# Gated attention layer followed by a chunked RWKV layer and final norm

A Trainium2 kernel in Tile, and a series of changes to it. Each change is traced through the code, then its result is given.

An even layer (attention plus gated MLP) and an odd RWKV layer run over 1024 tokens, most projections as fp32r matmuls on operands split into a high and a low tile. The odd layer's recurrence works on 16 chunks of 64 tokens: PE makes chunk products in PSUM, Activation and DVE evacuate them, Pool masks and decays, and DMAs pass blocks through DRAM tiles such as `MA_d`, `XT_d` and `Y_d`. The strings `SCAN_START`, `SCAN_STEP` and `SCAN_END` list the steps; `start` runs once, `step` six times for b = 0 to 5, and `end` handles the last two blocks, with c = 2b throughout. Large tiles come from 34 shared `s4` slots, part of them held as rings, and from small tags such as `UV` with three slots. Waits are derived from the order in which the code accesses each tile, and a tile receives its slot at its first write.

## The inputs

The reference program's inputs, by name, type and shape:

~~~text
x: float32 [1, 1024, 1024]
ln_even: float32 [1, 1024]
w_in_even: float32 [1, 1024, 3584]
gm_norm: float32 [1, 4, 128]
gm_ws: float32 [1, 4, 128, 128]
gm_b: float32 [1, 4, 128]
w_out_even: float32 [1, 1024, 1024]
ln_odd: float32 [1, 1024]
rw_mu: float32 [1, 6, 1024]
rw_wr: float32 [1, 1024, 1024]
rw_wk: float32 [1, 1024, 1024]
rw_wv: float32 [1, 1024, 1024]
rw_wg: float32 [1, 1024, 1024]
rw_w0: float32 [1, 1024]
rw_w1: float32 [1, 1024, 64]
rw_w2: float32 [1, 64, 1024]
rw_a0: float32 [1, 1024]
rw_a1: float32 [1, 1024, 64]
rw_a2: float32 [1, 64, 1024]
rw_kk: float32 [1, 1024]
rw_ka: float32 [1, 1024]
rw_rk: float32 [1, 16, 64]
rw_lnw: float32 [1, 1024]
rw_lnb: float32 [1, 1024]
rw_wo: float32 [1, 1024, 1024]
final_norm: float32 [1024]
~~~

## The kernel

This version passes the check below. Parts that the changes do not touch are left out, as marked.

~~~python
import math
from contextlib import ExitStack
import concourse.bass as bass
import concourse.tile as tile
from concourse import mybir
from concourse._compat import with_exitstack
F32 = mybir.dt.float32
F32R = mybir.dt.float32r
I32 = mybir.dt.int32
AF = mybir.ActivationFunctionType
OP = mybir.AluOpType
AX = mybir.AxisListType
S = 1024
D = 1024
P = 128
KT = D // P
NB = S // P
CB = 256
GW = 512
HD = 64
NHD = 16
NC = 16
CH = 64
EPS = 1e-6
BIG = 1e30
C0 = math.exp(-0.5)
MAN = {mybir.EngineType.PE, mybir.EngineType.DVE, mybir.EngineType.Activation}
ENG = {mybir.EngineType.PE, mybir.EngineType.DVE, mybir.EngineType.Activation, mybir.EngineType.Pool}
N4 = 34
LQ = 3
SQ = 5
GELU0 = math.sqrt(2.0 / math.pi)
GELU1 = 0.044715 * GELU0
NY = 4
NA = 6
NT = 4
XD = 6
GR = 9
FT = ((("BK", 3), ("BK", 3), ("BK", 3)), (("Nt", 1), ("tm", 1), ("FX", 1)), (("UV", 3), ("UV", 3), ("UV", 3)))
N2 = 7
EVEN_PLAN = (
    "q0 k0 h0 z2 h1 q1 h2 k1 h3 va0 s0 h4 u0 h5 z3 h6 z0 h7 va1 s1 u1 z1")
SCAN_START = (
    "g4 L2 g4 L4 L3 g7 al0 al1 sM0 ip0 wx2 g2 sc0 L7 g2 sc1 dec0 L9 uv0 ld2 g3 wx3 sc2 g2 wx4 sc3 dec1 g2 lM0 T0 "
    "ld3 L6 g4 mA0 mY0 ia0 L5 g2 al2 wx5 g2 sc4 T1 ld4 g3 al3 sM1 ie0 sc5 dec2 g3 wx6 ib8 sc6 g2 sc7 dec3 uv1 T2 "
    "zs0 g3 ic0 g4 wx7 mA1 mY1 ip1 lM1 lX0 keep0 g4 T3 g5 L8 mx0 xl0 V0 uv2 ma0 g2 wx8 xl1 ia1 mA2 g2 xl2 mb0 ie1 "
    "W0 ld5 mA3 g2 xl3 ib3")
SCAN_STEP = (
    "U0 al0 ib2 st0 al1 Y0 uv1 keep1 mA0 mA1 W1 sM0 sc0 ib3 ld6 U1 sc1 g1 mY0 mY1 ic0 st1 dec0 lM0 Y1 g1 W2 keep2 "
    "ip0 lX0 gx1 uv2 sc2 Yd0 T0 g1 sc3 ia0 ld7 mx0 ma0 dec1 ie0 g2 mb0 g2 T1 g2 ib3 gl2")
SCAN_END = (
    "Lr1 S0 Fl0 U0 ib2 g1 Fm0 Lr5 Lr2 st0 Y0 keep1 mY0 mY1 g1 W1 ib3 Lr6 uv1 Lr7 Ls5 U1 ic0 Ls2 gx1 lX0 Ls7 st1 "
    "Sb0 Y1 Ls1 Ls6 Fv0 W2 keep2 Fl1 mx0 g4 ma0 g2 mb0 Yd0 Lr0 g2 Pl1 U2 Fm1 Fy0 st2 Fv1 Lr4 Lr3 Fy1 Y2 W3 Ls0 "
    "Ft0 Ls3 U3 Fs0 Y3 R3 Ft1 Pl0 Ls4 Fl2 Fl3 Fm2 Pl7 Fm3 Fv2 Pl3 Fs1 p5 p3 Fy2 Fv3 p4 Fy3 p2 p5 p27 Fl4 S1 Ft2 "
    "Pl4 p2 Pl2 Fl5 Fs2 Pl6 p6 Fm4 Yd1 p5 Fm5 Fv4 Fy4 Ft3 p11 p16 Fs3 Fv5 Fy5 p3 p2 Pn1 Ft4 Pn0 Fs4 p4 p21 Fl7 "
    "Fl6 Fm6 Fm7 Pl5 Fv6 Ft5 p12 p2 Fs5 Fy6 Fv7 p30 Fy7 Po1 Pn2 Pn4 p13 Po2 Ft6 Fs6 Pn3 p14 Ft7 Po0 Po4 p13 Fs7 "
    "p3 p27 Pn5 Pn6 p26 Po6 Po5 Pn7 Po3 Po7")
def order(text):
    for tok in text.split():
        name = tok.rstrip("0123456789")
        yield name, int(tok[len(name):])
def bc(ap, n, p=P):
    return bass.AP(tensor=ap.tensor, offset=ap.offset, ap=[[0, p], [1, n]])
class Ctx:
    def s4(self, shape, dtype, name):
        return self.p4.tile(shape, dtype, name=name, tag="s4", bufs=N4)
    def s2(self, shape, dtype, name):
        return self.p2.tile(shape, dtype, name=name, tag="s2", bufs=N2)
    def bA(self, shape, name):
        return self.ps.tile(shape, F32, name=name, tag="bA", bufs=3)
    def bB(self, shape, name):
        return self.ps.tile(shape, F32, name=name, tag="bB", bufs=1)
    def bC(self, shape, name):
        return self.ps.tile(shape, F32, name=name, tag="bC", bufs=2)
    def bD(self, shape, name):
        return self.ps.tile(shape, F32, name=name, tag="bD", bufs=1)
def split(g, raw, shape, name, sub):
    nc = g.nc
    hi, lo = g.s4(shape, F32R, name + "h"), g.s4(shape, F32R, name + "l")
    nc.scalar.activation(hi, raw, AF.Copy)
    sub.tensor_tensor(lo, raw, hi.bitcast(F32), OP.subtract)
    return hi, lo
def load_half(g, w, c0, i):
    raw = g.s4([P, 4, CB], F32, "wraw")
    g.nc.sync.dma_start(raw, w[i * 512:(i + 1) * 512, c0:c0 + CB].rearrange("(k p) c -> p k c", p=P))
    return raw
def split_wk(g, raws, sub=None):
    return [split(g, raw, [P, 4, CB], "w", sub or (g.nc.vector if i else g.nc.gpsimd)) for i, raw in enumerate(raws)]
def wk(t):
    return (lambda k: t[k // 4][0][:, k % 4, :]), (lambda k: t[k // 4][1][:, k % 4, :])
def load_wk(g, w, c0, sub=None):
    return wk(split_wk(g, [load_half(g, w, c0, i) for i in range(2)], sub))
def load_m(g, w, c0, i):
    raw = g.s4([P, KT, P], F32, "wraw")
    g.nc.sync.dma_start(raw, w[:, c0 + i * P:c0 + (i + 1) * P].rearrange("(k p) c -> p k c", p=P))
    return raw
def split_wm(g, raws, sub=None):
    return [split(g, raw, [P, KT, P], "w", sub or (g.nc.vector if i else g.nc.gpsimd)) for i, raw in enumerate(raws)]
def wm(t):
    return (lambda k, m: t[m][0][:, k, :]), (lambda k, m: t[m][1][:, k, :])
def load_wm(g, w, c0):
    return wm(split_wm(g, [load_m(g, w, c0, i) for i in range(2)]))
def mm3(nc, ps, ah, al, bh, bl):
    n = 0
    for k in range(KT):
        for a, b in ((ah, bh), (ah, bl), (al, bh)):
            nc.tensor.matmul(ps, a(k), b(k), start=(n == 0), stop=(n == 3 * KT - 1))
            n += 1
def token_major(g, x, w, evac, fs=(0, 1)):
    tokens_major(g, x, ((w, evac),), fs)
def tokens_major(g, x, parts, fs=(0, 1), ahead=lambda b, i: None):
    ps = [None] * len(parts)
    for b in range(4 * fs[0], 4 * fs[-1] + 4):
        sl = slice((b % 4) * P, (b % 4 + 1) * P)
        for i, ((wh, wl), evac) in enumerate(parts):
# ... lines 116 to 120 left out
            if b % 2:
                evac(b // 2, ps[i])
def chan_major(g, x, w, evac, fs=(0, 1)):
    wh, wl = w
    for f in fs:
# ... lines 126 to 130 left out
def rstd(g, ss, scale, eps, n):
    nc = g.nc
    v = g.sm.tile([P, n], F32, name=f"rv{n}")
    nc.vector.tensor_scalar(v, ss, scale, eps, op0=OP.mult, op1=OP.add)
    s = g.sm.tile([P, n], F32, name=f"rs{n}")
    nc.scalar.activation(s, v, AF.Sqrt)
    r = g.sm.tile([P, n], F32, name=f"rr{n}")
    nc.vector.reciprocal(r, s)
    t = g.sm.tile([P, n], F32, name=f"rt{n}")
# ... lines 140 to 144 left out
def norm_T(g, xts, xn_of, gain, dst, junk=None):
    nc = g.nc
    n = len(xts)
    ss = g.sm.tile([P, n], F32, name=f"ss{n}")
# ... lines 149 to 161 left out
def even_layer(g, a):
    nc, tc = g.nc, g.tc
    x = a["x"][0]
    W = a["w_in_even"][0]
    hh = {(kk, f): g.s4([P, 2, 512], F32R, "hh") for f in range(2) for kk in range(4)}
    hl = {(kk, f): g.s4([P, 2, 512], F32R, "hl") for f in range(2) for kk in range(4)}
    X = (hh, hl)
    lnb = g.s4([P, D], F32, "lnb")
    junk = g.s4([P, D], F32, "junk")
    xt = [g.s4([P, D], F32, "xt") for _ in range(NB)]
    def load_x(b0, b1):
        for b in range(b0, b1):
            nc.sync.dma_start(xt[b], x[b * P:(b + 1) * P, :])
    rs = {}
    def stat(b):
        ss = g.sm.tile([P, 1], F32, name="ss")
        nc.scalar.activation(junk, xt[b], AF.Square, accum_out=ss)
        return lambda: rs.update({b: rstd(g, ss, 1.0 / D, EPS, 1)})
    def scale(b, n=1):
        for i in range(n):
            sl = slice(i * D // n, (i + 1) * D // n)
            nc.vector.scalar_tensor_tensor(xt[b][:, sl], xt[b][:, sl], rs[b], lnb[:, sl], op0=OP.mult, op1=OP.mult)
    def transposed(b, qs=(0, 1)):
        sl = slice((b % 4) * P, (b % 4 + 1) * P)
        for q in qs:
            pt = g.bC([P, 4, P], "pt")
            for k in range(4):
                nc.tensor.transpose(pt[:, k, :], xt[b][:, (4 * q + k) * P:(4 * q + k + 1) * P], g.ident)
            for i in range(2):
                h = hh[2 * q + i, b // 4][:, :, sl]
                src = pt[:, 2 * i:2 * i + 2, :]
                nc.scalar.activation(h, src, AF.Copy)
                nc.vector.tensor_tensor(hl[2 * q + i, b // 4][:, :, sl], src, h.bitcast(F32), OP.subtract)
    def ev_v(c):
        def f(b2, ps):
            vt = g.s4([P, 2, 4, 2, HD], F32R, "vt")
            src = ps.rearrange("p j (h d) -> p j h d", d=HD)
            for j in range(2):
                o = vt[:, j, :, 0, :]
                nc.scalar.activation(o, src[:, j], AF.Copy)
                nc.vector.tensor_tensor(vt[:, j, :, 1, :], src[:, j], o.bitcast(F32), OP.subtract)
            for i in range(2):
                nc.sync.dma_start(g.dv_d[2 * c + i][:, 2 * b2:2 * b2 + 2],
                                  vt[:, :, 2 * i:2 * i + 2].bitcast(F32).rearrange("p j h e d -> p j h (e d)"))
        return f
    def ev_qk(c, dram, scale):
        def fn(m, f, ps):
            th = g.s2([P, 512], F32R, "th")
            tl = g.s2([P, 512], F32R, "tl")
            nc.scalar.activation(th, ps, AF.Copy, scale=scale)
            nc.vector.scalar_tensor_tensor(tl, ps, scale, th.bitcast(F32), op0=OP.mult, op1=OP.subtract)
            sl = slice(f * 512, (f + 1) * 512)
            nc.sync.dma_start(dram[2 * c + m][:, 0, sl], th.bitcast(F32))
            nc.sync.dma_start(dram[2 * c + m][:, 1, sl], tl.bitcast(F32))
        return fn
    st = {}
    def ev_va(c):
        st["va"] = [g.s4([P, 4, CB], F32, "va") for _ in range(2)]
        def fn(b2, ps):
            v = st["va"][b2 // 2][:, 2 * (b2 % 2):2 * (b2 % 2) + 2, :]
            gelu2(v, ps, 2)
        return fn
    def spatial(c):
        va = st["va"]
        ss = g.sm.tile([P, NB, 2], F32, name="vss", bufs=1)
# ... lines 227 to 253 left out
    def silu2(o, ps):
        nc.scalar.activation(o, ps, AF.Tanh, scale=0.5)
        nc.vector.scalar_tensor_tensor(o, o, 1.0, ps, op0=OP.add, op1=OP.mult)
    def ev_u(c):
        def fn(m, f, ps):
            t = g.s2([P, 512], F32, "ug")
            gelu2(t, ps, 1)
            s = st["sp"][m][:, f * 512:(f + 1) * 512]
            nc.gpsimd.tensor_tensor(s, s, t, OP.mult)
        return fn
    def ev_z(c):
        if c >= 2:
            for m in range(2):
                st["z", 2 * c + m - 4] = g.s4([P, S], F32, "zg")
        def fn(m, f, ps):
            if c >= 2:
                silu2(st["z", 2 * c + m - 4][:, f * 512:(f + 1) * 512], ps)
                return
            z = g.s2([P, 512], F32, "zg")
            silu2(z, ps)
            s = st["sp"][m][:, f * 512:(f + 1) * 512]
            (nc.vector if m else nc.gpsimd).tensor_tensor(s, s, z, OP.mult)
            nc.sync.dma_start(g.y_d[f][2 * c + m], s)
        return fn
    def gate(p, ob):
        z = st.pop(("z", p))
        nc.gpsimd.tensor_tensor(z, z, ob, OP.mult)
        for f in range(2):
            nc.sync.dma_start(g.y_d[f][4 + p], z[:, f * 512:(f + 1) * 512])
    def W_va(c): return load_wk(g, W, 512 + c * CB)
    def W_q(c): return load_wm(g, W, 1024 + c * CB)
    def W_k(c): return load_wm(g, W, 1536 + c * CB)
    def W_u(c): return load_wm(g, W, c * CB)
    def W_z(c): return load_wm(g, W, 2560 + c * CB)
    plan = list(order(EVEN_PLAN))
    chunks = [t for t in plan if t[0] not in ("h", "s", "c")]
# ... lines 290 to 301 left out
    warm = g.sm.tile([P, 1], F32, name="warm", bufs=1)
# ... lines 303 to 376 left out
def bias_tiles(g):
    nc, tc = g.nc, g.tc
    with tc.tile_pool(name="bias", bufs=1, reuse_waits="tile") as bp:
        di = bp.tile([P, S], I32, name="di")
        nc.gpsimd.iota(di, pattern=[[-1, S]], base=896, channel_multiplier=1)
        dist = bp.tile([P, S], F32, name="dist")
        nc.gpsimd.tensor_copy(dist, di)
        cnt = bp.tile([P, S], F32, name="cnt")
        t = bp.tile([P, S], F32, name="t")
        m = bp.tile([P, S], I32, name="m")
        mf = bp.tile([P, S], F32, name="mf")
        ve = nc.gpsimd
        nc.vector.tensor_scalar(m, di, 3, None, op0=OP.bitwise_and)
        m2 = bp.tile([P, S], I32, name="m2")
# ... lines 391 to 404 left out
        for h in range(8):
            tb = bp.tile([P, S], F32, name="tb", bufs=2)
# ... lines 407 to 409 left out
class Attention:
    def __init__(self, g):
        self.g = g
        self.st = ExitStack()
        self.pool = self.st.enter_context(g.tc.tile_pool(name="att", bufs=1, reuse_waits="tile"))
    def close(self):
        self.st.close()
    def head(self, h):
# ... lines 418 to 422 left out
        QW = 256
        dq, dk = g.dq_d[p], g.dk_d[p]
        qs = pool.tile([P, S], F32R, name="qs", bufs=2)
        kh = pool.tile([P, S], F32R, name="kh", bufs=1)
# ... lines 427 to 430 left out
        if e == 0:
            self.den = g.sm.tile([P, 2, NB], F32, name="den")
            self.ob = g.s4([P, S], F32, "ob")
        kl = pool.tile([P, S], F32R, name="kl", bufs=1)
# ... lines 435 to 437 left out
        tb = pool.tile([P, S], F32, name="tb", bufs=1)
        nc.sync.dma_start(tb, g.tb_d[h])
        vt = pool.tile([P, NB, 2 * HD], F32R, name="vt", bufs=1)
        nc.sync.dma_start(vt.bitcast(F32), g.dv_d[p][:, :, e])
        for qq in range(S // QW):
            nj = 2 * qq + 2
            ng = (nj + 3) // 4
            pth = [pool.tile([P, 4, QW], F32R, name="pth", bufs=2) for _ in range(ng)]
            ptl = [pool.tile([P, 4, QW], F32R, name="ptl", bufs=2) for _ in range(ng)]
            for i in range(2):
# ... lines 448 to 457 left out
                sc = pool.tile([P, S], F32, name="sc", bufs=2)
                mn = g.sm.tile([P, 1], F32, name="mn")
# ... lines 460 to 478 left out
            o2 = pool.tile([HD, QW], F32, name="o2", bufs=1)
# ... lines 480 to 483 left out
        rec = g.sm.tile([P, 2, NB], F32, name="rec")
        nc.vector.reciprocal(rec, den)
        nc.vector.tensor_scalar(rec, rec, 0.5, None, op0=OP.mult)
        rx = pool.tile([P, NB, 2, HD], F32, name="sc", bufs=2)
# ... lines 488 to 496 left out
def even_out(g, a, hT):
    nc, tc = g.nc, g.tc
    W = a["w_out_even"][0]
    x = a["x"][0]
    with tc.tile_pool(name="e3", bufs=2, reuse_waits="tile") as pool:
        ws = [load_wk(g, W, c * CB) for c in range(D // CB)]
        lnb = pool.tile([P, D], F32, name="lnb", bufs=1)
# ... lines 504 to 506 left out
        for b in range(NB):
            xt = pool.tile([P, D], F32, name="xt")
            nc.scalar.dma_start(xt, x[b * P:(b + 1) * P, :])
            yt = pool.tile([P, KT, P], F32, name="yt")
            nc.sync.dma_start(yt, g.y_d[b // 4][:, :, (b % 4) * P:(b % 4 + 1) * P].rearrange("k p t -> p k t"))
            yh = pool.tile([P, KT, P], F32R, name="yh")
            yl = pool.tile([P, KT, P], F32R, name="yl")
# ... lines 514 to 523 left out
            xn = pool.tile([P, D], F32, name="xn")
# ... lines 525 to 535 left out
def odd_params(g, a):
# ... lines 537 to 546 left out
    g.pr = pr = c.tile([P, 12, KT], F32, name="pr")
    nc.scalar.activation(pr.rearrange("p i k -> p (i k)"), pp[:, 0:96], AF.Copy)
    g.lnbT = pr[:, 11]
    for n, i, s, o in (("w0h", 6, 0.5, 0.0), ("a0h", 7, 0.5, 0.0), ("kkn", 8, -0.5, 0.0), ("kah", 9, 0.5, 0.0),
                       ("kam", 9, -0.5, 1.0)):
        t = c.tile([P, KT], F32, name=n)
        nc.vector.tensor_scalar(t, pr[:, i], s, o, op0=OP.mult, op1=OP.add)
        setattr(g, n, t)
    g.onemu = c.tile([P, 6, KT], F32, name="onemu")
    nc.vector.tensor_scalar(g.onemu, pr[:, 0:6], -1.0, 1.0, op0=OP.mult, op1=OP.add)
    g.sel = c.tile([P, 32], F32, name="sel")
# ... lines 558 to 596 left out
def mixed(g, hT, i, fs, x):
    nc = g.nc
    xh, xl = x
    for f in fs:
        for kk in range(4):
            h = g.s4([P, 2, 512], F32R, "xh")
            l = g.s4([P, 2, 512], F32R, "xl")
            for j in range(2):
                k = 2 * kk + j
                t = g.s2([P, 512], F32, "xm")
                if j and i == 0:
                    nc.vector.tensor_scalar(t, hT[kk, f][:, j, 1:513], g.onemu[:, i, k:k + 1], None, op0=OP.mult)
                else:
                    nc.scalar.activation(t, hT[kk, f][:, j, 1:513], AF.Copy, scale=g.onemu[:, i, k:k + 1])
                nc.vector.scalar_tensor_tensor(t, hT[kk, f][:, j, 0:512], g.pr[:, i, k:k + 1], t,
                                               op0=OP.mult, op1=OP.add)
                nc.scalar.activation(h[:, j], t, AF.Copy)
                (nc.vector if j or not i else nc.gpsimd).tensor_tensor(l[:, j], t, h[:, j].bitcast(F32), OP.subtract)
            xh[kk, f], xl[kk, f] = h, l
# ... lines 616 to 626 left out
class Prep:
    def __init__(self, g, a, pool):
        self.g, self.a, self.pool = g, a, pool
        self.TH = pool.tile([P, S], F32R, name="TH")
        self.UA = pool.tile([P, S], F32R, name="UA")
        self.w2 = {}
    def second(self, p):
        if p not in self.w2:
            g, nc = self.g, self.g.nc
            self.w2 = {p: []}
            for n in ("rw_w2", "rw_a2"):
                raw = self.pool.tile([P, P], F32, name="w2", bufs=1)
                for i in range(2):
                    nc.sync.dma_start(raw[64 * i:64 * i + 64], self.a[n][0][:, p * P:(p + 1) * P])
                hi = self.pool.tile([P, P], F32R, name=n + "h", bufs=2)
                lo = self.pool.tile([P, P], F32R, name=n + "l", bufs=2)
# ... lines 643 to 646 left out
    def __call__(self, p, f, pk):
# ... lines 648 to 651 left out
        ks = pool.tile([P, 512], F32, name="ks", bufs=2)
        nc.scalar.activation(ks, pk, AF.Copy)
        rt = pool.tile([P, 512], F32, name="rl", bufs=2)
        nc.sync.dma_start(rt, g.r_d[p][:, sl])
        pz = g.bB([P, 2, 512], "pz")
        tz = pool.tile([P, 2, 512], F32, name="tz", bufs=2)
        for i, ((wh, wl), src, b) in enumerate(zip(self.second(p), (self.TH, self.UA), (g.w0h, g.a0h))):
            nc.tensor.matmul(pz[:, i], wh, src[:, sl], start=True, stop=False)
            nc.tensor.matmul(pz[:, i], wl, src[:, sl], start=False, stop=True)
            nc.scalar.activation(tz[:, i], pz[:, i], AF.Tanh, bias=b[:, p:p + 1], scale=0.5)
        tw, ta = tz[:, 0], tz[:, 1]
        nc.vector.tensor_scalar(tw, tw, 0.5, 0.5, op0=OP.mult, op1=OP.add)
        L = pool.tile([P, 512], F32, name="L", bufs=2)
        E = tw
# ... lines 666 to 670 left out
        AR = pool.tile([P, 8, 2, CH], F32, name="AR", bufs=2)
        BK = pool.tile([P, 8, 2, CH], F32, name="BK", bufs=2)
        nc.vector.scalar_tensor_tensor(AR[:, :, 0, 1:CH], c3(ks)[:, :, 1:CH], kk, E3[:, :, 0:CH - 1],
                                       op0=OP.mult, op1=OP.mult)
        nc.vector.tensor_scalar(AR[:, :, 0, 0:1], c3(ks)[:, :, 0:1], kk, None, op0=OP.mult)
        (nc.vector if p % 2 else nc.gpsimd).tensor_tensor(AR[:, :, 1, :], c3(rt), E3, OP.mult)
        nc.vector.scalar_tensor_tensor(BK[:, :, 0, :], c3(ta), 1.0, c3(ks), op0=OP.add, op1=OP.mult)
        nc.vector.scalar_tensor_tensor(BK[:, :, 0, :], BK[:, :, 0, :], g.kkn[:, p:p + 1], En, op0=OP.mult, op1=OP.mult)
# ... lines 679 to 682 left out
        nc.scalar.activation(sq, ks, AF.Square, scale=kk)
        nc.vector.scalar_tensor_tensor(ta, rt, rk, ta, op0=OP.mult, op1=OP.mult)
        pss = g.bC([64, 512], "pt")
        nc.tensor.matmul(pss[0:32], g.sel, sq, start=True, stop=True)
        nc.tensor.matmul(pss[32:64], g.sel, ta, start=True, stop=True)
        so = pool.tile([64, 512], F32, name="so", bufs=1)
        nc.vector.tensor_copy(so, pss)
        nc.sync.dma_start(g.ss_d[:, p, sl], so[0:2])
        nc.sync.dma_start(g.bo_d[:, p, sl], so[32:34])
        nc.sync.dma_start(g.A_d[:, f * 8:(f + 1) * 8, p], AR)
        nc.sync.dma_start(g.BK_d[0:64, f * 8:(f + 1) * 8, p], BK[0:64])
        for j in range(2):
            nc.sync.dma_start(g.BK_d[64:128, f * 8:(f + 1) * 8, p, 1 - j], BK[64:128, :, j])
def odd_layer(g, a, hT, wt, out):
    nc, tc = g.nc, g.tc
    st = ExitStack()
    pool = st.enter_context(tc.tile_pool(name="prep", bufs=1, reuse_waits="tile"))
    prep = Prep(g, a, pool)
    def store(dst, ps, func):
        t = g.s2([P, 512], F32, "rt")
        nc.scalar.activation(t, ps, func)
        nc.sync.dma_start(dst, t)
    def ev_r(c):
        return lambda m, f, ps: store(g.r_d[2 * c + m][:, f * 512:(f + 1) * 512], ps, AF.Copy)
    def ev_k(c):
        return lambda m, f, ps: prep(2 * c + m, f, ps)
    def ev_v(c):
        def fn(b2, ps):
            t = g.s2([P, 2, 2, CB // 2], F32, "rt")
            for j in range(2):
                nc.scalar.activation(t[:, j].rearrange("p e (q d) -> p e q d", d=CH),
                                     ps[:, j].rearrange("p (q e d) -> p e q d", e=2, d=CH), AF.Copy)
                nc.sync.dma_start(g.v_d[(2 * b2 + j) * P:(2 * b2 + j + 1) * P, :, c * P:(c + 1) * P], t[:, j])
        return fn
    plan = []
    for i, n, fn, ld, ev in ((0, "rw_wr", chan_major, load_wm, ev_r), (2, "rw_wk", chan_major, load_wm, ev_k),
                             (3, "rw_wv", token_major, load_wk, ev_v)):
        for c in range(D // CB):
            plan.append((i, a[n][0], fn, ld, ev, c))
    w = load_wm(g, plan[0][1], 0)
    xn = ({}, {})
# ... lines 724 to 726 left out
    for j, (i, W, fn, ld, ev, c) in enumerate(plan):
        if c == 0:
            x, xn = xn, ({}, {})
        if j + 1 < len(plan):
            nxt = plan[j + 1][3](g, plan[j + 1][1], plan[j + 1][5] * CB)
        else:
            gate = Gate(g, a["rw_wg"][0], xn)
            gate.load(0)
            gate.load(1)
            gate.split(0)
            gate.split(1)
        if j == 9:
            norms(g)
        if j == XD:
            mixed_out(g, hT, 5, 1, g.xg_d)
        if c == 3:
            ni = plan[j + 1][0] if j + 1 < len(plan) else 5
            fn(g, x, w, ev(c), (0,))
            mixed(g, hT, ni, (0,), xn)
            fn(g, x, w, ev(c), (1,))
            if ni != 5:
                mixed(g, hT, ni, (1,), xn)
        else:
            fn(g, x, w, ev(c))
        w = nxt
    st.close()
    g.p2s.close()
    late = st.enter_context(tc.tile_pool(name="scan", bufs=1, reuse_waits="tile"))
    gate.pool = late
    g.s2 = lambda shape, dtype, name: late.tile(shape, dtype, name=name, bufs=1)
    rw = Rwkv(g, late)
    for c in range(2):
        rw.load(c)
    o = Out(g, a, out, late)
    with tc.manual_schedule(engines=ENG | {mybir.EngineType.SP}):
        rw.start(gate)
        for b in range(NB - 2):
            rw.step(b, gate)
    with tc.manual_schedule(engines=ENG | {mybir.EngineType.SP}):
        rw.end(gate, o)
    st.close()
class Gate:
    def __init__(self, g, W, x):
        self.g, self.W, self.x = g, W, x
        self.raw, self.w, self.pool = {}, {}, None
        self.rest = self.pieces()
    def load(self, n):
        g = self.g
        if n < GR:
            raw = g.s4([P, KT, P], F32, "wraw")
        else:
            raw = self.pool.tile([P, KT, P], F32, name="wraw", bufs=1)
        self.raw[n] = raw
        g.nc.sync.dma_start(raw, self.W[:, (n % KT) * P:(n % KT + 1) * P].rearrange("(k p) c -> p k c", p=P))
    def split(self, n):
        nc = self.g.nc
        self.w[n] = split(self.g, self.raw.pop(n), [P, KT, P], "w", nc.vector if n < 2 or n >= KT else nc.gpsimd)
    def load_x(self, kk):
        for j in range(2):
            self.x[j][kk, 1] = t = self.x[j][kk, 0]
            self.g.nc.sync.dma_start(t.bitcast(F32), self.g.xg_d[j][kk])
    def mm(self, n, ps, k):
        nc, f = self.g.nc, n // KT
        (wh, wl), xh, xl = self.w[n], self.x[0][k // 2, f], self.x[1][k // 2, f]
        for i, (u, v) in enumerate(((wh, xh), (wh, xl), (wl, xh))):
            nc.tensor.matmul(ps, u[:, k], v[:, k % 2], start=(k == 0 and i == 0), stop=(k == KT - 1 and i == 2))
    def finish(self, n, ps):
# ... lines 794 to 806 left out
def norms(g):
    nc = g.nc
    g.rn = rn = g.consts.tile([P, NB, 32], F32, name="rn")
# ... lines 810 to 819 left out
class Rwkv:
    def __init__(self, g, pool):
# ... lines 822 to 825 left out
        X = self.ring("X", 0, 1, [P, 2, KT, CH])
        for e in range(2):
            nc.gpsimd.memset(X[32 + 64 * e:64 + 64 * e, :, :, 0:32], 0.0)
        self.Ws = pool.tile([P, KT, CH], F32, name="Ws")
    def ring(self, name, c, n, shape):
        k = name, c % n
        if k not in self.rings:
            self.rings[k] = self.g.s4(shape, F32, name)
        return self.rings[k]
    def load(self, c):
        g, nc = self.g, self.g.nc
        A = self.ring("A", c, NA, [P, KT, 2, CH])
        nc.sync.dma_start(A, g.A_d[:, c])
        BK = self.pool.tile([P, KT, 2, CH], F32, name="BK", bufs=3)
        nc.sync.dma_start(BK, g.BK_d[:, c])
        self.T[c] = dict(A=A, BK=BK)
    def load_uv(self, c):
        g, nc, pool = self.g, self.g.nc, self.pool
        UV = pool.tile([P, 2, KT, CH], F32, name="UV", bufs=3)
        v = g.v_d[c * CH:(c + 1) * CH]
        for e in range(2):
            r = 64 - 64 * e
            nc.sync.dma_start(UV[r:r + 64, e].rearrange("t q d -> t (q d)"), v[:, e])
        self.T[c]["UV"] = UV
    def scores(self, c, qq):
        g, nc, t = self.g, self.g.nc, self.T[c]
        A, BK = t["A"], t["BK"]
        if qq == 0:
            t["MY"] = self.ring("MY", c, NY, [P, NHD, CH])
        pm = self.pm[:, :, qq]
        for i in range(4):
            q = 4 * qq + i
            for j in range(2):
                for e in range(2):
                    r, o = slice(64 * e, 64 * e + 64), slice(64 * (e ^ j), 64 * (e ^ j) + 64)
                    nc.tensor.matmul(pm[o, e, i], BK[r, q, e ^ j], A[r, q, 1], start=True, stop=True)
        nc.scalar.activation(t["MY"].rearrange("p (e q) t -> p e q t", e=2)[:, :, 4 * qq:4 * qq + 4], pm, AF.Copy)
    def alphas(self, c):
        g, nc, t = self.g, self.g.nc, self.T[c]
        M = self.ring("M", c // 2, 2, [P, 2, KT, CH])
        t["AK"] = AK = self.ring("AK", c // 2, 3, [P, 2, KT, CH])[:, c % 2]
        pa, pk = g.bC([P, KT, CH], "pt"), g.bC([P, KT, CH], "pt")
        for q in range(KT):
            for e in range(2):
                r = slice(64 * e, 64 * e + 64)
                nc.tensor.matmul(pa[r, q], t["A"][r, q, 0], t["BK"][r, q, e], start=True, stop=True)
            for e in range(2):
                r, o = slice(64 * e, 64 * e + 64), slice(64 - 64 * e, 128 - 64 * e)
                nc.tensor.matmul(pk[o, q], t["BK"][r, q, 1 - e], t["A"][r, q, 0], start=True, stop=True)
        nc.scalar.activation(M[:, c % 2], pa, AF.Copy)
        nc.scalar.activation(AK, pk, AF.Copy)
    def store_M(self, b2):
        M = self.ring("M", b2, 2, None)
        for k in range(4):
            b = k % 2
            self.g.nc.sync.dma_start(self.g.MA_d[b2][k].rearrange("c q t s -> t (c q) s"),
                                     M[32 * k:32 * k + 32, :, :, 32 * b:32 * b + 32].rearrange("p c q s -> p (c q) s"))
    def decayed(self, c):
        g, BK = self.g, self.T[c]["BK"]
        if c < NC - 1:
            v = BK.rearrange("p q j t -> p q (j t)")
            g.nc.gpsimd.tensor_tensor(v, v, g.EC[:, :, c:c + 1].to_broadcast([P, KT, P]), OP.mult)
    def transposed(self, c):
        g, nc = self.g, self.g.nc
        if c < NC - 1:
            BK = self.T[c]["BK"]
            self.T[c]["BKT"] = BKT = self.ring("BKT", c, NT, [P, KT, P])
            for q in range(2):
                pt = g.bC([P, 4, P], "pt")
                for i in range(4):
                    nc.tensor.transpose(pt[:, i, :], BK[:, 4 * q + i].rearrange("p j t -> p (j t)"), g.ident)
                nc.scalar.activation(BKT[:, 4 * q:4 * q + 4], pt, AF.Copy)
    def mask_AK(self, c):
        nc, t = self.g.nc, self.T[c]
        for r in (slice(0, 64), slice(64, 128)):
            nc.gpsimd.affine_select(t["AK"][r], t["AK"][r], pattern=[[0, KT], [1, CH]], compare_op=OP.is_ge, fill=0.0,
                                    base=-1, channel_multiplier=-1)
    def mask_MY(self, c):
        nc, t = self.g.nc, self.T[c]
        for r in (slice(0, 64), slice(64, 128)):
            nc.gpsimd.affine_select(t["MY"][r], t["MY"][r], pattern=[[0, NHD], [1, CH]], compare_op=OP.is_ge, fill=0.0,
                                    base=0, channel_multiplier=-1)
    def tmp(self):
        return self.pool.tile([P, 1024], F32, name="tm", bufs=1)
    def load_M(self, b2):
        g, nc, pool = self.g, self.g.nc, self.pool
        Nf = pool.tile([P, 1056], F32, name="Nt", bufs=1)
        Nt = Nf[:, 0:1024].rearrange("p (t s) -> p t s", s=32)
        m = g.MA_d[b2]
        for par in range(2):
            nc.sync.dma_start(Nf[64 * par:64 * par + 64, 0:1024], m.rearrange("k c q t s -> (k c q) (t s)"))
        self.T[2 * b2]["Nt"] = Nf, Nt
    def inverse_p(self, b2):
        g, nc, pool = self.g, self.g.nc, self.pool
        Xf = pool.tile([P, 544], F32, name="xm", bufs=1)
        nc.gpsimd.memset(Xf, 0.0)
        DN = pool.tile([P, 2, 4, 8, 8], F32, name="DN", bufs=1)
# ... lines 923 to 927 left out
    def inverse_a(self, b2):
# ... lines 929 to 931 left out
        X = Xf[:, 0:512].rearrange("p (c t) -> p c t", t=32)
# ... lines 933 to 945 left out
    def inverse_d(self, b2):
# ... lines 947 to 950 left out
        for par in range(2):
            h = slice(64 * par, 64 * par + 64)
            nc.vector.tensor_copy(Xd[h, :, :, 0:8], D[h, :, par:8:2])
        nc.vector.tensor_copy(Nd, D.rearrange("p k c t -> p k t c"))
        self.rows = (s for i in range(1, 4) for s in self.inverse_b(b2, i))
    def inverse_b(self, b2, i):
# ... lines 957 to 959 left out
        R = g.sm.tile([P, 12, 8], F32, name="R", bufs=1)
# ... lines 961 to 974 left out
    def inverse_c(self, b2):
        X, xd = self.T[2 * b2]["inv"][1], self.g.XT_d[b2]
        for par in range(2):
            self.g.nc.sync.dma_start(xd[:, :, :, :, par].rearrange("k c q a t -> (k c q) a t"),
                                     X[64 * par:64 * par + 64])
# ... lines 980 to 985 left out
    def merge_x(self, b2):
        nc, X = self.g.nc, self.ring("X", b2, 1, None)
        self.T[2 * b2]["mg"] = mg = self.pool.tile([P, 2, KT, 32], F32, name="rt", bufs=2)
        nc.vector.transpose(mg.rearrange("p c q t -> p (c q) t"), X.rearrange("p c q t -> p (c q) t")[:, :, 0:32])
    def merge_a(self, b2):
        g, nc = self.g, self.g.nc
        X, M = self.ring("X", b2, 1, None), self.ring("M", b2, 2, None)
        pt = g.bC([P, 2, KT, 32], "pt")
        self.T[2 * b2]["mh"] = mh = self.pool.tile([P, 2, KT, 32], F32, name="rt", bufs=2)
        for c in range(2):
            for q in range(KT):
                for e in range(2):
                    r, o = slice(64 * e + 32, 64 * e + 64), slice(64 * e, 64 * e + 32)
                    nc.tensor.matmul(pt[o, c, q], M[r, c, q, 0:32], X[r, c, q, 32:64], start=True, stop=True)
        for e in range(2):
            o = slice(64 * e, 64 * e + 32)
            nc.scalar.activation(mh[o], pt[o], AF.Copy)
    def merge_b(self, b2):
        g, nc = self.g, self.g.nc
        X, mg, mh = self.ring("X", b2, 1, None), self.T[2 * b2]["mg"], self.T[2 * b2]["mh"]
        pt = g.bC([P, 2, KT, 32], "pt")
        for c in range(2):
            for q in range(KT):
                for e in range(2):
                    o = slice(64 * e, 64 * e + 32)
                    nc.tensor.matmul(pt[o, c, q], mg[o, c, q], mh[o, c, q], start=True, stop=True)
        for e in range(2):
            o = slice(64 * e, 64 * e + 32)
            nc.scalar.activation(X[o, :, :, 32:64], pt[o], AF.Copy)
    def Wkeys(self, c):
        g, nc, t = self.g, self.g.nc, self.T[c]
        self.pw = pw = g.bA([P, KT, CH], "ch")
        for q in range(KT):
            for e in range(2):
                o, r = slice(64 * e, 64 * e + 64), slice(64 - 64 * e, 128 - 64 * e)
                nc.tensor.matmul(pw[o, q], t["AK"][r, q], t["UV"][r, e, q], start=q == 0, stop=False)
            yield
# ... lines 1023 to 1033 left out
    def U(self, c):
        g, nc, t = self.g, self.g.nc, self.T[c]
        X = self.ring("X", c // 2, 1, None)
        pu = g.bA([P, KT, CH], "ch")
        rest = self.Wkeys(c + 1) if c < NC - 1 else iter(())
        for q in range(KT):
            for e in range(2):
                o = slice(64 * e, 64 * e + 64)
                nc.tensor.matmul(pu[o, q], X[o, c % 2, q], self.Ws[o, q], start=True, stop=True)
            next(rest, None)
        for e in range(2):
            o = slice(64 * e, 64 * e + 64)
            nc.scalar.activation(t["UV"][o, e], pu[o], AF.Copy)
    def new_S(self, c):
        S = self.pool.tile([P, KT, CH], F32, name="S", bufs=3)
        self.T[c]["S"] = S
        return S
    def keep(self, c):
        g = self.g
        if c < NC - 1:
            S = self.new_S(c + 1)
            g.nc.gpsimd.tensor_tensor(S, self.T[c]["S"], g.EC[:, :, c:c + 1].to_broadcast([P, KT, CH]), OP.mult)
    def state(self, c):
        g, nc, t = self.g, self.g.nc, self.T[c]
        if c < NC - 1:
            pd = g.bA([P, KT, CH], "ch")
            for q in range(KT):
                for e in range(2):
                    r = slice(64 * e, 64 * e + 64)
                    nc.tensor.matmul(pd[r, q], t["BKT"][:, q, r], t["UV"][:, e, q], start=True, stop=True)
            S = self.T[c + 1]["S"]
            nc.vector.tensor_tensor(S, pd, S, OP.add)
    def Yout(self, c):
        g, nc, t = self.g, self.g.nc, self.T[c]
        self.py = g.bD([P, KT, CH], "py")
        for q in range(KT):
            for e in range(2):
                nc.tensor.matmul(self.py[64 - 64 * e:128 - 64 * e, q], t["MY"][:, 8 * e + q], t["UV"][:, e, q],
                                 start=q == 0, stop=False)
    def Ystate(self, c):
        g, nc, t = self.g, self.g.nc, self.T[c]
        py, Y = self.py, self.Y
        for q in range(KT):
            for e in range(2):
                r, o = slice(64 * e, 64 * e + 64), slice(64 - 64 * e, 128 - 64 * e)
                nc.tensor.matmul(py[o, q], t["A"][r, q, 1], t["S"][r, q], start=False, stop=q == KT - 1)
            if q < KT - 1:
                yield
        yield
        nc.scalar.activation(Y[:, c % 2], py, AF.Copy)
    def store_Y(self, b):
        for e in range(2):
            self.g.nc.sync.dma_start(self.g.Y_d[b].rearrange("(c t) h d -> t c h d", c=2)[:, :, 8 * e:8 * e + 8],
                                     self.Y[64 - 64 * e:128 - 64 * e])
    def start(self, gate):
        g, nc = self.g, self.g.nc
        def zs(i):
            nc.gpsimd.memset(self.new_S(0), 0.0)
        self.pm = g.bB([P, 2, 2, 4, CH], "pm")
        ops = dict(L=gate.load, wx=gate.split, xl=gate.load_x, ld=self.load,
                   g=lambda i: [next(gate.rest, None) for _ in range(i)],
                   sc=lambda i: self.scores(i // 2, i % 2), al=self.alphas, sM=self.store_M, lM=self.load_M,
                   ip=self.inverse_p, ia=self.inverse_a, ie=self.inverse_d, ib=lambda i: [next(self.rows, None) for _ in range(i)],
                   ic=self.inverse_c, lX=self.load_X, mx=self.merge_x, ma=self.merge_a, mb=self.merge_b,
                   dec=self.decayed, T=self.transposed, mA=self.mask_AK, mY=self.mask_MY,
                   uv=self.load_uv, V=lambda i: list(self.Wkeys(i)), W=self.W, keep=self.keep, zs=zs)
        for name, i in order(SCAN_START):
            ops[name](i)
    def ops(self, b, gate):
        c = 2 * b
        return dict(
            U=lambda i: self.U(c + i), st=lambda i: self.state(c + i), keep=lambda i: self.keep(c + i),
            W=lambda i: self.W(c + i), sc=lambda i: self.scores(c + 4 + i // 2, i % 2),
            al=lambda i: self.alphas(c + 4 + i), sM=lambda i: self.store_M(b + 2 + i),
            lM=lambda i: self.load_M(b + 2 + i), ip=lambda i: self.inverse_p(b + 2 + i),
            ia=lambda i: self.inverse_a(b + 2 + i),
            ie=lambda i: self.inverse_d(b + 2 + i), ib=lambda i: [next(self.rows, None) for _ in range(i)],
            ic=lambda i: self.inverse_c(b + 1 + i), lX=lambda i: self.load_X(b + 1 + i),
            mx=lambda i: self.merge_x(b + 1 + i), ma=lambda i: self.merge_a(b + 1 + i),
            mb=lambda i: self.merge_b(b + 1 + i), dec=lambda i: self.decayed(c + 4 + i),
            T=lambda i: self.transposed(c + 4 + i), Y=lambda i: self.Yout(c + i),
            mA=lambda i: self.mask_AK(c + 4 + i), mY=lambda i: self.mask_MY(c + 2 + i), R=lambda i: list(self.Ystate(c + i)),
            uv=lambda i: self.load_uv(c + 2 + i), ld=lambda i: c + i < NC and self.load(c + i),
            g=lambda i: [next(gate.rest, None) for _ in range(i)],
            gl=lambda i: b + KT + i < 2 * KT and gate.load(b + KT + i),
            gx=lambda i: b + KT + i < 2 * KT and gate.split(b + KT + i),
            Yd=lambda i: self.store_Y(b + i))
    def new_Y(self):
        self.Y = self.pool.tile([P, 2, KT, CH], F32, name="Y", bufs=1)
    def step(self, b, gate):
        self.new_Y()
        ops = self.ops(b, gate)
        for name, i in order(SCAN_STEP):
            ops[name](i)
    def end(self, gate, o):
        g = self.g
        ops = self.ops(NB - 2, gate)
        def store_Y(i):
            self.store_Y(NB - 2 + i)
            if i == 0:
                self.new_Y()
        self.new_Y()
        ops.update(Yd=store_Y, S=lambda i: o.setup_norm() if i else o.setup(), Sb=lambda i: o.bonus(), Lr=o.load, Ls=o.split, Fl=o.operands, Fm=o.centre, Fv=o.variance, Fy=o.scaled,
                   Ft=o.gated, Fs=o.parts, Pl=o.residual, p=o.project, Pn=o.norm, Po=o.store)
        for name, i in order(SCAN_END):
            ops[name](i)
class Out:
    def __init__(self, g, a, out, pool):
        self.g, self.a, self.out, self.pool = g, a, out, pool
        self.raw, self.w, self.T = {}, {}, {}
        self.rest = self.pieces()
# ... lines 1145 to 1150 left out
    def setup_norm(self):
        g = self.g
        self.fn = g.s4([P, D], F32, "fn")
        fn = self.a["final_norm"]
        g.nc.sync.dma_start(self.fn, bass.AP(tensor=fn.tensor, offset=fn.offset, ap=[[0, P], [1, D]]))
        self.junk = g.s4([P, D], F32, "junk")
    def bonus(self):
        g, nc = self.g, self.g.nc
        self.bon = g.sm.tile([P, NB, NHD], F32, name="bon", bufs=1)
# ... lines 1160 to 1162 left out
        nc.scalar.activation(self.bon, pt, AF.Copy)
    def load(self, j):
        g, c, i = self.g, j // 2, j % 2
        self.raw[j] = raw = g.s4([P, 4, CB], F32, "wraw")
        src = self.a["rw_wo"][0][i * 512:(i + 1) * 512, c * CB:(c + 1) * CB]
        g.nc.sync.dma_start(raw, src.rearrange("(k p) c -> p k c", p=P))
    def split(self, j):
        nc = self.g.nc
        self.w[j] = split(self.g, self.raw.pop(j), [P, 4, CB], "w", nc.vector if j % 3 == 0 else nc.gpsimd)
    def operands(self, b):
        g, nc = self.g, self.g.nc
        t = self.T.setdefault(b, {})
        Y, vt, t["sq"] = [self.pool.tile([P, 1056 if k == "Nt" else 1024], F32, name=k, bufs=n)[:, 0:1024]
# ... lines 1176 to 1181 left out
    def centre(self, b):
        g, nc, t = self.g, self.g.nc, self.T[b]
        Y = t["Y"]
        mu = g.sm.tile([P, NHD], F32, name="gmu")
# ... lines 1186 to 1189 left out
    def variance(self, b):
        g, nc, t = self.g, self.g.nc, self.T[b]
        var = g.sm.tile([P, NHD], F32, name="gvar")
# ... lines 1193 to 1196 left out
    def scaled(self, b):
        nc, t = self.g.nc, self.T[b]
        Y = t["Y"]
# ... lines 1200 to 1215 left out
    def parts(self, b):
        t = self.T[b]
        t["yh"], t["yl"] = split(self.g, t["sg"], [P, KT, P], "y", self.g.nc.gpsimd)
    def residual(self, b):
        self.T.setdefault(b, {})["x1"] = x1 = self.g.s4([P, D], F32, "x1")
        self.g.nc.sync.dma_start(x1, self.g.x1_d[b])
# ... lines 1222 to 1237 left out
    def project(self, n):
        for _ in range(n):
            next(self.rest)
    def norm(self, b):
        g, nc = self.g, self.g.nc
        x1 = self.T[b]["x1"]
        ss = g.sm.tile([P, 1], F32, name="ss")
# ... lines 1245 to 1247 left out
    def store(self, b):
        self.g.nc.sync.dma_start(self.out[0, b * P:(b + 1) * P, :], self.T[b]["x1"])
@with_exitstack
def build(ctx, tc, a, out):
# ... lines 1252 to 1255 left out
    pool = lambda **kw: ctx.enter_context(tc.tile_pool(bufs=1, **kw))
    g.consts = pool(name="consts")
    g.sm = ctx.enter_context(tc.tile_pool(name="small", bufs=2))
    g.p4 = pool(name="p4")
    g.p2s = ctx.enter_context(ExitStack())
    g.p2 = g.p2s.enter_context(tc.tile_pool(bufs=1, name="p2", side="right"))
# ... lines 1262 to 1265 left out
    g.ident = g.consts.tile([P, P], F32, name="ident")
    nc.vector.tensor_scalar(g.ident, jp, 0.0, None, op0=OP.is_equal)
    g.EC = g.consts.tile([P, KT, NC], F32, name="EC")
    g.tb_d = [dram.tile([P, S], F32, name=f"tb{i}") for i in range(8)]
    g.dv_d = [dram.tile([P, NB, 2, 2 * HD], F32, name=f"dv{i}") for i in range(4)]
    g.dq_d = [dram.tile([P, 2, S], F32, name=f"dq{i}") for i in range(4)]
    g.dk_d = [dram.tile([P, 2, S], F32, name=f"dk{i}") for i in range(4)]
    g.y_d = [dram.tile([KT, P, 512], F32, name=f"y{f}") for f in range(2)]
    g.x1_d = [dram.tile([P, D], F32, name=f"x1_{b}") for b in range(NB)]
    g.r_d = [dram.tile([P, S], F32, name=f"r_{p}") for p in range(KT)]
    g.sg_d = dram.tile([KT, P, S], F32, name="sg_d")
    g.A_d = dram.tile([P, NC, KT, 2, CH], F32, name="A_d")
    g.BK_d = dram.tile([P, NC, KT, 2, CH], F32, name="BK_d")
    g.xg_d = [[dram.tile([P, 2, 512], F32, name=f"xg{j}_{kk}") for kk in range(4)] for j in range(2)]
    g.v_d = dram.tile([S, 2, D // 2], F32, name="v_d")
    g.ss_d = dram.tile([2, KT, S], F32, name="ss_d")
    g.bo_d = dram.tile([2, KT, S], F32, name="bo_d")
    g.MA_d = [dram.tile([4, 2, KT, 32, 32], F32, name=f"MA_{b}") for b in range(NB)]
    g.XT_d = [dram.tile([4, 2, KT, 16, 2, 32], F32, name=f"XT_{b}") for b in range(NB)]
    g.Y_d = [dram.tile([P, NHD, CH], F32, name=f"Y_{b}") for b in range(NB)]
# ... lines 1286 to 1290 left out
_INS = ["x", "ln_even", "w_in_even", "gm_norm", "gm_ws", "gm_b", "w_out_even", "ln_odd", "rw_mu", "rw_wr", "rw_wk",
        "rw_wv", "rw_wg", "rw_w0", "rw_w1", "rw_w2", "rw_a0", "rw_a1", "rw_a2", "rw_kk", "rw_ka", "rw_rk", "rw_lnw",
        "rw_lnb", "rw_wo", "final_norm"]
def kernel(**inputs):
# ... lines 1295 to 1299 left out
    aps = {n: nc.dram_tensor(f"in_{n}_dram", arrays[f"in_{n}_dram"].shape, F32, kind="ExternalInput").ap()
           for n in _INS}
    out = nc.dram_tensor("out_0_dram", (1, S, D), F32, kind="ExternalOutput").ap()
# ... lines 1303 to 1307 left out
~~~

## The check

Each version is built for the chip and then run in the instruction-level simulator with its race detector on. The run must end, and the outputs must be finite and agree with the reference within bounds. A version can fail by a data race (a PSUM bank conflict among them), a semaphore race, a deadlock, NaN or inf, wrong values, a read of memory that it has not written, or a refusal by the build. The simulator fills memory that was never written with NaN and refuses most reads of bytes that still belong to an earlier tile. Tile gives a tile its slot at its first write; tiles of one tag take their slots in the order in which the code first writes them, while other ready work may be reordered; a deadlock over slots is found when the kernel is built.

## Change 1, to the kernel above

~~~diff
--- before.py
+++ after.py
@@ -41,10 +41,10 @@
 EVEN_PLAN = (
     "q0 k0 h0 z2 h1 q1 h2 k1 h3 va0 s0 h4 u0 h5 z3 h6 z0 h7 va1 s1 u1 z1")
 SCAN_START = (
-    "g4 L2 g4 L4 L3 g7 al0 al1 sM0 ip0 wx2 g2 sc0 L7 g2 sc1 dec0 L9 uv0 ld2 g3 wx3 sc2 g2 wx4 sc3 dec1 g2 lM0 T0 "
-    "ld3 L6 g4 mA0 mY0 ia0 L5 g2 al2 wx5 g2 sc4 T1 ld4 g3 al3 sM1 ie0 sc5 dec2 g3 wx6 ib8 sc6 g2 sc7 dec3 uv1 T2 "
-    "zs0 g3 ic0 g4 wx7 mA1 mY1 ip1 lM1 lX0 keep0 g4 T3 g5 L8 mx0 xl0 V0 uv2 ma0 g2 wx8 xl1 ia1 mA2 g2 xl2 mb0 ie1 "
-    "W0 ld5 mA3 g2 xl3 ib3")
+    "vp3 al0 vp1 al1 sM0 ip0 vp2 lM0 vp2 ia0 ie0 g4 L2 sc0 g4 L4 L3 sc1 dec0 ib8 ld2 g7 wx2 g2 sc2 L7 g2 sc3 dec1 "
+    "L9 uv0 T0 ld3 g3 wx3 ic0 ip1 lX0 g2 wx4 T1 al2 mA0 mY0 g2 L6 ld4 g4 sc4 L5 g2 wx5 mx0 al3 sM1 V0 uv2 ma0 sc5 "
+    "dec2 g2 mb0 T2 g3 lM1 sc6 g3 wx6 sc7 dec3 ia1 mA1 mY1 uv1 g2 zs0 g3 ie1 T3 g4 wx7 keep0 g4 mA2 g5 L8 xl0 g2 "
+    "wx8 xl1 g2 xl2 W0 ld5 mA3 g2 xl3 ib3")
 SCAN_STEP = (
     "U0 al0 ib2 st0 al1 Y0 uv1 keep1 mA0 mA1 W1 sM0 sc0 ib3 ld6 U1 sc1 g1 mY0 mY1 ic0 st1 dec0 lM0 Y1 g1 W2 keep2 "
     "ip0 lX0 gx1 uv2 sc2 Yd0 T0 g1 sc3 ia0 ld7 mx0 ma0 dec1 ie0 g2 mb0 g2 T1 g2 ib3 gl2")
@@ -693,6 +693,22 @@
         nc.sync.dma_start(g.BK_d[0:64, f * 8:(f + 1) * 8, p], BK[0:64])
         for j in range(2):
             nc.sync.dma_start(g.BK_d[64:128, f * 8:(f + 1) * 8, p, 1 - j], BK[64:128, :, j])
+def last_values(g, x, w, evac):
+    wh, wl = w
+    for b in range(4, 8):
+        sl = slice((b % 4) * P, (b % 4 + 1) * P)
+        if b % 2 == 0:
+            ps = g.bA([P, 2, CB], "pj")
+        n = 0
+        for k in range(KT):
+            for i, v in ((0, wh), (0, wl), (1, wh)):
+                g.nc.tensor.matmul(ps[:, b % 2, :], x[i][k // 2, 1][:, k % 2, sl], v(k), start=(n == 0), stop=(n == 3 * KT - 1))
+                n += 1
+            if k == 3:
+                yield
+        if b % 2:
+            evac(b // 2, ps)
+        yield
 def odd_layer(g, a, hT, wt, out):
     nc, tc = g.nc, g.tc
     st = ExitStack()
@@ -708,7 +724,7 @@
         return lambda m, f, ps: prep(2 * c + m, f, ps)
     def ev_v(c):
         def fn(b2, ps):
-            t = g.s2([P, 2, 2, CB // 2], F32, "rt")
+            t = g.s2([P, 512], F32, "XT").rearrange("p (j e c) -> p j e c", j=2, e=2)
             for j in range(2):
                 nc.scalar.activation(t[:, j].rearrange("p e (q d) -> p e q d", d=CH),
                                      ps[:, j].rearrange("p (q e d) -> p e q d", e=2, d=CH), AF.Copy)
@@ -743,9 +759,11 @@
             ni = plan[j + 1][0] if j + 1 < len(plan) else 5
             fn(g, x, w, ev(c), (0,))
             mixed(g, hT, ni, (0,), xn)
-            fn(g, x, w, ev(c), (1,))
             if ni != 5:
+                fn(g, x, w, ev(c), (1,))
                 mixed(g, hT, ni, (1,), xn)
+            else:
+                gate.last = last_values(g, x, w, ev(c))
         else:
             fn(g, x, w, ev(c))
         w = nxt
@@ -1090,7 +1108,7 @@
         def zs(i):
             nc.gpsimd.memset(self.new_S(0), 0.0)
         self.pm = g.bB([P, 2, 2, 4, CH], "pm")
-        ops = dict(L=gate.load, wx=gate.split, xl=gate.load_x, ld=self.load,
+        ops = dict(vp=lambda i: [next(gate.last, None) for _ in range(i)], L=gate.load, wx=gate.split, xl=gate.load_x, ld=self.load,
                    g=lambda i: [next(gate.rest, None) for _ in range(i)],
                    sc=lambda i: self.scores(i // 2, i % 2), al=self.alphas, sM=self.store_M, lM=self.load_M,
                    ip=self.inverse_p, ia=self.inverse_a, ie=self.inverse_d, ib=lambda i: [next(self.rows, None) for _ in range(i)],
~~~

The change defers the second half of the last value projection into `rw.start` as the generator `last_values`, stages it through an `XT` tile, and reorders `SCAN_START`. Two things are to be checked: whether the `s4` tiles that `last_values` still reads leave enough slots for the tiles first written before it ends, and whether `UV`'s three slots serve the order `uv0`, `uv2`, `uv1` and the loads in `step`.

`last_values` reads eight `x` tiles (`x[i][k // 2, 1]`, two sets of four) and the four split tiles of `w`. The gate holds eight tiles from `mixed(g, hT, ni, (0,), xn)` and four from `gate.split(0)` and `gate.split(1)`, whose raw tiles end with the splits: 24. `X`, `A` for chunks 0 and 1, and the `M` and `AK` pair that `al0` and `al1` share add five, so 29 of `N4 = 34` are held. The generator yields twice for each of four `b`; `vp3`, `vp1`, `vp2`, `vp2` make eight calls, so its work ends before `L2` asks for a slot, and twelve tiles come free.

`UV` chunks 0, 2 and 1 fill three empty slots; they read `v_d` rows below 192, while `last_values` writes rows from 512. In step 0, `uv1` loads chunk 3 after `st0` and `Y0`, the last readers of chunk 0. `uv2` loads chunk 4 after `U1`, `st1` and `Y1` finish chunk 1. Slots come from a free pool, so chunk 2 keeps its own until the next step. Later steps likewise replace c, then c+1.

Verdict: it passes the check.

Result: the version passed the check.

## Change 2, to the kernel above

~~~diff
--- before.py
+++ after.py
@@ -49,7 +49,7 @@
     "U0 al0 ib2 st0 al1 Y0 uv1 keep1 mA0 mA1 W1 sM0 sc0 ib3 ld6 U1 sc1 g1 mY0 mY1 ic0 st1 dec0 lM0 Y1 g1 W2 keep2 "
     "ip0 lX0 gx1 uv2 sc2 Yd0 T0 g1 sc3 ia0 ld7 mx0 ma0 dec1 ie0 g2 mb0 g2 T1 g2 ib3 gl2")
 SCAN_END = (
-    "Lr1 S0 Fl0 U0 ib2 g1 Fm0 Lr5 Lr2 st0 Y0 keep1 mY0 mY1 g1 W1 ib3 Lr6 uv1 Lr7 Ls5 U1 ic0 Ls2 gx1 lX0 Ls7 st1 "
+    "Lr1 S0 Fl0 U0 ib2 g1 Fm0 Lr5 Lr2 st0 Y0 keep1 mY0 mY1 g1 W1 ib3 Lr6 uv1 Lr7 Ls5 U1 Ls2 gx1 lX0 Ls7 ic0 st1 "
     "Sb0 Y1 Ls1 Ls6 Fv0 W2 keep2 Fl1 mx0 g4 ma0 g2 mb0 Yd0 Lr0 g2 Pl1 U2 Fm1 Fy0 st2 Fv1 Lr4 Lr3 Fy1 Y2 W3 Ls0 "
     "Ft0 Ls3 U3 Fs0 Y3 R3 Ft1 Pl0 Ls4 Fl2 Fl3 Fm2 Pl7 Fm3 Fv2 Pl3 Fs1 p5 p3 Fy2 Fv3 p4 Fy3 p2 p5 p27 Fl4 S1 Ft2 "
     "Pl4 p2 Pl2 Fl5 Fs2 Pl6 p6 Fm4 Yd1 p5 Fm5 Fv4 Fy4 Ft3 p11 p16 Fs3 Fv5 Fy5 p3 p2 Pn1 Ft4 Pn0 Fs4 p4 p21 Fl7 "
~~~

The change moves `ic0` in `SCAN_END` from just after `U1` to just after `Ls7`, so that `Ls2`, `gx1` and `lX0` now precede it. Two things are to be checked: whether `inverse_c` has written `XT_d` for the last block before `load_X` reads it, and whether the `xm` tile that `inverse_c` stores is complete and still holds its slot at the new position.

`end` calls `self.ops(NB - 2, gate)`, so b = 6. There `ic` is `self.inverse_c(b + 1 + i)` and `lX` is `self.load_X(b + 1 + i)`, both for block 7. `g.XT_d` is a list of eight DRAM tiles, one per block, and `XT_d[7]` is filled by the two DMAs of `inverse_c(7)`. The order is now `U1 Ls2 gx1 lX0 Ls7 ic0`. Waits follow the order of accesses in the code: at `lX0` no earlier write of `XT_d[7]` exists to wait for, and the only edge made between the two on that tile is the reverse one, holding the stores of `inverse_c` until the read is over. The six steps use other blocks' tiles, so the read returns bytes that were never written.

The `xm` tile is not at fault. The last step's `ie0` and `ib3` begin block 7's rows, and `ib2` and `ib3` before `U1` bring the count to 8, the same as the `ib8` for block 0. `SCAN_END` contains no `ip`, so `inverse_p` makes no new `xm` tile to claim its single slot. A complete tile is stored after its reader has fetched NaN for block 7's inverse.

Verdict: it produces NaN or inf.

Result: the version produced NaN or inf.

~~~text
NonfiniteError: XT_7_144 has 16384 nan elements, 100%
~~~

## Change 3, to the kernel above

~~~diff
--- before.py
+++ after.py
@@ -1083,7 +1083,7 @@
         nc.scalar.activation(Y[:, c % 2], py, AF.Copy)
     def store_Y(self, b):
         for e in range(2):
-            self.g.nc.sync.dma_start(self.g.Y_d[b].rearrange("(c t) h d -> t c h d", c=2)[:, :, 8 * e:8 * e + 8],
+            self.g.nc.scalar.dma_start(self.g.Y_d[b].rearrange("(c t) h d -> t c h d", c=2)[:, :, 8 * e:8 * e + 8],
                                      self.Y[64 - 64 * e:128 - 64 * e])
     def start(self, gate):
         g, nc = self.g, self.g.nc
~~~

The change issues the two DMAs of `store_Y` from the Activation queue, `nc.scalar`, in place of the SP queue, `nc.sync`. Two things are to be checked: whether each DMA waits for the activations in `Ystate` that fill `Y` and finishes before that single slot is rewritten, and whether every later read of `Y_d` waits for stores that now complete on another queue.

`Y` is one tile with `bufs=1`, and `Ystate` writes `Y[:, c % 2]` by `nc.scalar.activation`. Each DMA of `store_Y` reads 64 partitions of both halves, so it has a read-after-write edge to both activations. That edge follows from the tile and the code order, and the places of `Yd0` and `Yd1` are unchanged. The awaited activations stand earlier in Activation's own queue, so the wait cannot block itself. `new_Y` makes the next tile, whose first write needs both DMAs complete. The Trainium skill, "DMA: Bandwidth & Descriptors", states that the full 16 means all data has landed, and the DMA engines reach it without further work from Activation, so no circle forms.

`g.Y_d` has eight DRAM tiles. Steps write 0 to 5, `Yd0` and `Yd1` in `SCAN_END` write 6 and 7, and the two DMAs of a block cover disjoint heads. The `Fl` steps stand in `SCAN_END`, with `Fl6` and `Fl7` after `Yd1`, so each read follows its stores and waits on their semaphores. The same page states that sharing a queue does not order dependent DMAs, so leaving SP removes no ordering.

Verdict: it passes the check.

Result: the version passed the check.
